# A change to a kernel

A Trainium2 kernel in raw Bass. Each change is traced through the code before it is run; then its result is given, and at the end why.

## The inputs

From the reference program:

~~~python
D_MODEL = 1024
BATCH = 1
SEQ = 1024
DEPTH = 1
HEAD_DIM = 64
Q_BLOCK = 128
EPS = 1e-6
A_HEADS = 8
A_W = A_HEADS * HEAD_DIM
B_HEADS = 8
B_W = B_HEADS * HEAD_DIM
B_Q_RANK = 256
B_KV_RANK = 128
IDX_HEADS = 8
IDX_DIM = 32
IDX_TOPK_MAX = 256
C_GROUPS = ((128, 1), (512, 4), (2048, 16))
C_HEADS_PER_GROUP = 4
C_HEADS = C_HEADS_PER_GROUP * len(C_GROUPS)
C_W = C_HEADS * HEAD_DIM
IN_WIDTHS = (A_W, A_W, A_W, A_HEADS, A_W,
             B_Q_RANK, B_KV_RANK, IDX_DIM, IDX_HEADS, B_W,
             C_W, C_W, C_W, C_W,
             D_MODEL, D_MODEL, D_MODEL)
D_IN = sum(IN_WIDTHS)
kernel_name = "hybrid_fox_dsa_dilated_gated"
F32 = jnp.float32
_drawn_inputs = setup_inputs
def setup_inputs(seed: int = 0) -> dict:
    key = jax.random.key(seed)
    ks = jax.random.split(key, 16)
    nrm = lambda k, shape, fan_in: jax.random.normal(k, shape, F32) * (fan_in ** -0.5)
    return {
        "x": jax.random.normal(ks[0], (BATCH, SEQ, D_MODEL), F32),
        "norm_g": 1.0 + 0.05 * jax.random.normal(ks[1], (DEPTH, D_MODEL), F32),
        "w_in": nrm(ks[2], (DEPTH, D_MODEL, D_IN), D_MODEL),
        "b_forget": 1.0 + 0.5 * jax.random.normal(ks[3], (DEPTH, A_HEADS), F32),
        "g_cq": 1.0 + 0.05 * jax.random.normal(ks[4], (DEPTH, B_Q_RANK), F32),
        "w_uq": nrm(ks[5], (DEPTH, B_Q_RANK, B_W), B_Q_RANK),
        "w_uq_idx": nrm(ks[6], (DEPTH, B_Q_RANK, IDX_HEADS * IDX_DIM), B_Q_RANK),
        "g_ckv": 1.0 + 0.05 * jax.random.normal(ks[7], (DEPTH, B_KV_RANK), F32),
        "w_ukv": nrm(ks[8], (DEPTH, B_KV_RANK, 2 * HEAD_DIM), B_KV_RANK),
        "w_a": nrm(ks[9], (DEPTH, A_W, D_MODEL), A_W),
        "w_b": nrm(ks[10], (DEPTH, B_W, D_MODEL), B_W),
        "w_c": nrm(ks[11], (DEPTH, C_W, D_MODEL), C_W),
        "w_o": nrm(ks[12], (DEPTH, D_MODEL, D_MODEL), D_MODEL),
        "final_g": 1.0 + 0.05 * jax.random.normal(ks[13], (D_MODEL,), F32),
    }
def setup_inputs(seed=0):
    import zlib
    import numpy as np
    out = dict(_drawn_inputs(seed))
    spreads = {}
    factors = {'g_ckv': 6.884}
    for name, (base, spread) in spreads.items():
        noise = np.random.default_rng([zlib.crc32(name.encode()), seed]).standard_normal(out[name].shape)
        drawn = base * np.exp(spread * noise) if base else spread * noise
        out[name] = __import__('jax').numpy.asarray(drawn.astype(out[name].dtype))
    for name, factor in factors.items():
        out[name] = (out[name] * factor).astype(out[name].dtype)
    return out
~~~

## The kernel

This version passes the check below. Parts that the changes do not touch are left out, as marked.

~~~python
from contextlib import ExitStack
import numpy as np
import concourse.bass as bass
from concourse import mybir
P = 128
D = 1024
T = 1024
KC = D // P
TB = T // P
HALF = 512
HD = 64
A_HEADS, B_HEADS, C_HEADS, IDX_HEADS = 8, 8, 12, 8
IDX_DIM = 32
TOPK = 256
PICKS = 6
BY_ACT = (4, 5)
EPS = 1e-6
SCALE = HD ** -0.5
C_GROUPS = ((128, 1), (512, 4), (2048, 16))
NEG = -1e30
CAUSAL = -1e38
WIDTHS = (("qa", 512), ("ka", 512), ("va", 512), ("fa", 8), ("za", 512), ("cq", 256), ("ckv", 128), ("kidx", 32),
          ("widx", 8), ("zb", 512), ("qc", 768), ("kc", 768), ("vc", 768), ("zc", 768), ("ga", D), ("gb", D), ("gc", D))
COL, at = {}, 0
# ... lines 25 to 29 left out
ALU = mybir.AluOpType
ACTF = mybir.ActivationFunctionType
RAW = 3
SPL = 3
EARLY = 1
RATE_B = 0.84
PTS = 4
LOW = 32
ROWS = P
PW = 432
NCH = {"a": 4, "b": 4, "c": 6}
def c_slope(h):
    return float(np.float32(2.0 ** (-8.0 * (h + 1) / C_HEADS)))
def build_plan():
    plan, uses, blocks = [], [0] * 4, []
    count = {"ring": 0, "tp": 0, "hs": 0, "S": 0, "L": 0, "unit": 0, "z": 0, "zt": 0, "qk": 0}
    tiles, unit_of_tp, units_seen, last_split = {}, [], [], {}
    def use(b):
        uses[b] += 1
        return b, uses[b] - 1
    def ring():
        count["ring"] += 1
        return use(2 + count["ring"] % 2)
    def nxt(name, n=1):
        count[name] += n
        return count[name] - n
    def step(kind, **kw):
        plan.append((kind, kw))
        return kw
    later, defer = [], [False]
    def flush_later():
        while later:
            later.pop(0)()
    soon = []
    def flush_soon():
        while soon:
            soon.pop(0)()
    def split(br, c):
        for t in range(2):
            z = step("z_split", c=c, th=t, zn=count["z"] - 2 + t, hs=nxt("hs"), br=br)
            last_split[br, t] = z["hs"]
    def shared(br, c):
        flush_soon()
        for th in range(2):
            share = ring()
            step("share", br=br, c=c, th=th, u=share)
            step("z_shared", br=br, c=c, th=th, zn=nxt("z"), share=share, held=last_split.get((br, th)))
        split(br, c)
    def tile_pieces(kind, c, src, chunks=KC, **kw):
        u = [use(0), use(1)]
        tiles[kind, c] = u
        def read(th):
            name = kind[0] if kind[0] in "zgw" else kind
            if name == "z":
                share = ring()
                step("share", br=kw["br"], c=c, th=th, u=share)
                step("z", c=c, u=u, th=th, zn=nxt("z"), zt=nxt("zt"), share=share, held=last_split.get((kw["br"], th)), **kw)
                if th:
                    soon.append(lambda: split(kw["br"], c))
                    if not defer[0]:
                        flush_soon()
            elif kind == "ea":
                step("z_early", c=c, u=u, th=th, zt=nxt("zt"))
            else:
                if name in ("qa", "ka"):
                    kw["n"] = nxt("qk")
                step(name, c=c, u=u, th=th, **kw)
        for base in range(0, chunks, 4):
            nk = min(4, chunks - base)
            last = base + nk == chunks
            blocks.append(dict(kind=kind, nk=nk, c=c, base=base, last=last, done=u[1]))
            n = len(blocks) - 1
            for th in range(2):
                step("block", n=n, base=base, nk=nk, u=u[th], th=th, first=base == 0, last=last, src=src)
                if last:
                    later.append(lambda th=th: read(th))
                    if not defer[0]:
                        flush_later()
                yield
    def tile(*args, **kw):
        for _ in tile_pieces(*args, **kw):
            pass
    fill, owed = [], [0.0]
    def pump(pieces):
        flush_soon()
        owed[0] += pieces
        while owed[0] >= 1 and fill:
            owed[0] -= 1
            flush_later()
            try:
                next(fill[0])
            except StopIteration:
                fill.pop(0)
                owed[0] += 1
        if not fill:
            owed[0] = 0.0
    def flush():
        while fill:
            pump(1)
        flush_later()
        flush_soon()
    picking = [("bit", n) for n in range(32)] + [("bound", 0), ("above", 0), ("above", 1), ("count", 0), ("equal", 0), ("equal", 1)]
    picking += [(kind, i) for i in range(2, TB) for kind in ("ties", "mask")]
    def pick():
        if picking:
            kind, n = picking.pop(0)
            step(kind, n=n)
    def pair_run(units, before, rate):
        n = len(units)
        defer[0] = True
        for s in range(n + 2):
            for f in before.get(s, []):
                f()
            def logits():
                x = units[s]
                x["slots"] = 2 if x["W"] > HALF else 1
                x.update(S=nxt("S", x["slots"]), L=nxt("L", 2), unit=nxt("unit"))
                units_seen.append(x)
                plan.append(("logits", x))
            def turn(x, groups):
                for g in x["groups"][groups]:
                    g.update(use=ring(), tp=nxt("tp"))
                    unit_of_tp.append(x)
                step("turn", unit=x, groups=groups)
            between = s < n and s >= 1 and units[s - 1]["W"] > HALF
            if s < n and not between:
                logits()
            if s >= 2:
                units[s - 2]["pv"] = ring()
                plan.append(("pv", units[s - 2]))
            if 1 <= s <= n:
                x = units[s - 1]
                parts = [(hh, c) for hh in range(2) for c in range(x["W"] // P)]
                x["groups"] = [dict(parts=parts[g0:g0 + 4]) for g0 in range(0, len(parts), 4)]
                if between:
                    turn(x, slice(0, 2))
                    logits()
                    turn(x, slice(2, None))
                else:
                    turn(x, slice(0, None))
            if s < n:
                plan.append(("exp", units[s]))
                if units[s]["br"] == "c" and s % 2 == 1:
                    pick()
            x = units[min(s, n - 1)]
            if x["br"] == "b" and s == 0:
                next(fill[0])
                owed[0] = 0.5
            elif x["br"] != "b" and s >= n:
                pump(1 if s == n else 0)
            elif x["br"] == "a" and x["ch"] == NCH["a"] - 1:
                pump(1 if x["b"] >= 3 else 0)
            elif x["br"] == "c" and x["ch"] in (0, NCH["c"] - 1):
                pump(1.25 if x["ch"] == 0 else 1.5)
            else:
                pump(2 * rate)
            flush_later()
        defer[0] = False
    def attend(br, after):
        units, before = [], {}
        for ch in range(NCH[br]):
            def next_fill(ch=ch):
                if br != "c" or ch:
                    flush()
                    fill.extend(qkv(br, ch + 1) if ch + 1 < NCH[br] else after())
            def v_turns(ch=ch):
                for half in range(2):
                    tiles["V" + br, ch, half] = ring()
                    step("v_turn", br=br, ch=ch, half=half, use=tiles["V" + br, ch, half])
            at = len(units)
            before.setdefault(at, []).append(next_fill)
            if br == "c" and ch == 0:
                before.setdefault(2, []).append(lambda: step("gates"))
                before.setdefault(4, []).append(lambda: step("gate_sums", u=[ring(), ring()]))
                before.setdefault(6, []).append(lambda: step("gate_split"))
            before.setdefault(at + 1, []).append(v_turns)
            if br == "a":
                for i in range(4):
                    def bcast(h=2 * ch + i % 2, th=i // 2):
                        tiles["negc", h, th] = ring()
                        step("c_bcast", h=h, th=th, u=tiles["negc", h, th])
                    before.setdefault(at - 5 + i if ch else (0, 0, 2, 3)[i], []).append(bcast)
            for b in range(TB):
                W = {0: P * min(b + 1, 2), 1: P * (b % 2 + 1), 2: P}[ch // 2] if br == "c" else P * (b + 1)
                units.append(dict(br=br, ch=ch, b=b, W=W))
        pair_run(units, before, 0.8)
    def qkv(br, ch):
        return [tile_pieces(w + br, ch, "h") for w in "qkv"]
    def share_turns(br):
        for half in range(2):
            step("share_turn", br=br, half=half, use=ring(), hs=nxt("hs"))
    def merge(br):
        n = NCH[br]
        early = EARLY if br == "a" else 0
        for c in range(early, n):
            for piece, _ in enumerate(tile_pieces("z" + br, c, "h", br=br)):
                if early and c == early + 2 and piece == 0:
                    later.append(lambda: shared(br, 0))
                    if not defer[0]:
                        flush_later()
                yield
        yield from tile_pieces("g" + br, 0, "h", br=br)
        for c in range(KC):
            ahead = {KC - 3: (KC - 2, KC - 1), KC - 2: (), KC - 1: ()} if br == "b" else {KC - 1: ()}
            for g in ahead.get(c, (c + 1,)):
                yield from tile_pieces("g" + br, g, "h", br=br)
            for th, _ in enumerate(tile_pieces("w" + br, c, "y", chunks=n, br=br, gate=tiles["g" + br, c])):
                if br == "b" and c >= KC - 3:
                    step("m_split", chunk=2 * (c - KC + 3) + th)
                yield
    step("phase", name="x")
    def x_pair(first, kp):
        step("x_turn", parts=[(2 * kp, first, 2), (2 * kp + 1, first, 2)], use=use(kp), hs=nxt("hs"))
    def x_turns(chunks):
        for kc in chunks:
            step("x_turn", parts=[(kc, TB // 2, 4)], use=use(kc % 4), hs=nxt("hs"))
    def turn_back(half, parts, free=None):
        for i, part in enumerate(parts):
            a = step("back", half=half, part=part, use=use(i % 4) if free else ring())
            if part < 3:
                a["hs"] = nxt("hs")
    def tokens(tb, chunks=range(KC)):
        step("tokens", tb=tb, chunks=chunks)
    step("x_norm", blocks=(0, 1))
    for kp in range(KC // 2):
        step("nat_split", part=kp)
        x_pair(0, kp)
    step("x_norm", blocks=(2, 3))
    tokens(0)
    step("x_norm", blocks=(4, 5))
    tokens(1, range(0, 4))
    for kp in range(KC // 2):
        x_pair(2, kp)
    tokens(1, range(4, KC))
    step("x_norm", blocks=(6, 7))
    step("token_norm", tb=0)
    tokens(2)
    x_turns(range(0, 4))
    step("token_norm", tb=1)
    tokens(3, range(0, 4))
    x_turns(range(4, KC))
    step("token_norm", tb=2)
    tokens(3, range(4, KC))
    step("split_ahead")
    step("token_norm", tb=3)
    tokens(4)
    step("token_norm", tb=4)
    tokens(5)
    turn_back(0, range(4), free=True)
    step("token_norm", tb=5)
    for tb in (6, 7):
        tokens(tb)
        step("token_norm", tb=tb)
    step("pw_split")
    fill.extend(qkv("c", 0) + qkv("c", 1))
    for parts in ((0, 1), (2, 3)):
        pump(1)
        turn_back(1, parts)
    low = {}
    def project(kind, c, th):
        step(kind, c=c, th=th, u=ring(), hs=nxt("hs"))
        low[kind, c] = count["hs"]
    pump(1)
    for th in range(2):
        project("i_q", 0, th)
    for h in range(2):
        step("i_stage", h=h, low=low["i_q", 0])
    pump(1)
    step("b_k", u=[ring(), ring()], hs=nxt("hs", 2))
    step("b_v", u=[ring()])
    pump(1)
    for h in range(IDX_HEADS):
        beside = [lambda: None, lambda: project("b_q", h // 2, h % 2), lambda: None, lambda: pump(1),
                  lambda: project("i_q", 1, h - 1) if h in (1, 2) else None,
                  lambda: pump(1) if h == IDX_HEADS - 1 else None]
        for i, other in zip(reversed(range(2, TB)), beside):
            step("i_dots", h=h, i=i, S=nxt("S"), n=h * 6 + TB - 1 - i)
            other()
        if h + 2 < IDX_HEADS:
            step("i_stage", h=h + 2, low=low["i_q", (h + 2) // 4])
    step("phase", name="c")
    attend("c", lambda: qkv("a", 0) + [merge("c")])
    step("phase", name="c_stats")
    for g in range(3):
        for half in range(2):
            step("stat_turn", g=g, half=half, use=ring())
    pump(1)
    step("stat_back", use=ring())
    defer[0] = True
    pump(1)
    share_turns("c")
    defer[0] = False
    step("phase", name="c_merge")
    while fill:
        pump(1)
        a = next(a for kind, a in reversed(plan) if kind == "block")
        b = blocks[a["n"]]
        if a["th"] == 0 and (b["kind"] == "gc" or b["base"] == 0 and (b["kind"] == "wc" or b["c"] in (2, 4))):
            pick()
    flush()
    assert not picking
    step("phase", name="a")
    attend("a", lambda: [tile_pieces("ea", c, "h") for c in range(EARLY)] + [merge("a")])
    step("phase", name="b")
    defer[0] = True
    next(fill[0])
    share_turns("a")
    pair_run([dict(br="b", ch=ch, b=b, W=(b + 1) * P) for ch in range(NCH["b"]) for b in range(TB)], {}, RATE_B)
    flush()
    step("phase", name="b_merge")
    fill.append(merge("b"))
    pump(2)
    share_turns("b")
    flush()
    step("phase", name="o")
    first_wo = len(blocks)
    for half in range(2):
        for cc in range(KC):
            blocks.append(dict(kind="wo", nk=4, c=cc, half=half))
    step("final", first=first_wo, uses=list(uses), S=count["S"])
    return plan, blocks, dict(unit_of_tp=unit_of_tp, units=units_seen, tiles=tiles, first_wo=first_wo)
def hybrid_layer_kernel(nc, x, norm_g, w_in, b_forget, g_cq, w_uq, w_uq_idx, g_ckv, w_ukv, w_a, w_b, w_c, w_o, final_g,
                        out):
    plan, blocks, info = build_plan()
    tiles, units = info["tiles"], info["units"]
    with ExitStack() as ctx:
        def sb(name, shape, dt=F32, es=ctx):
            return es.enter_context(nc.sbuf_tensor(name, shape, dt))
        def psum(name, cols):
            return ctx.enter_context(nc.psum_tensor(name, [P, cols], F32))
        def sem(name):
            return ctx.enter_context(nc.semaphore(name))
# ... lines 362 to 382 left out
        def at(kib, name, shape, dt=F32):
            with ExitStack() as es:
                if kib:
                    sb(name + "_below", [P, int(kib * 256)], F32, es)
                return sb(name, shape, dt, es)
# ... lines 388 to 403 left out
        Y = {"c": at(0, "yc", [P, 6, T]), "a": at(0, "ya", [P, 4, T]), "b": at(64, "yb", [P, 4, T])}
        Q = {"c": [at(k, f"qc{k}", [P, T]) for k in (24, 36)],
             "a": [at(k, f"qa{k}", [P, 2, T], F32R) for k in (80, 16)]}
        K = {"c": [at(k, f"kc{k}", [P, T]) for k in (28, 40)],
             "a": [at(k, f"ka{k}", [P, 2, T], F32R) for k in (88, 56)]}
        V = {"c": [at(k, f"vc{k}", [P, TB, P]) for k in (32, 44)], "a": [at(k, f"va{k}", [P, TB, P]) for k in (68, 24)],
             "b": at(96, "vb", [P, TB, HD])}
        VT = {"c": at(48, "vtc", [P, T]), "a": at(72, "vta", [P, T])}
        PR = {"c": at(52, "pc", [P, 2, 2 * P]), "a": at(28, "pa", [P, 2, T]), "b": at(32, "pb", [P, 2, T])}
        PT = {"c": at(54, "ptc", [P, 4, 4, P]), "a": at(36, "pta", [P, 4, 4, P]), "b": at(40, "ptb", [P, 4, 4, P])}
# ... lines 414 to 424 left out
        YH = {"c": at(0, "ych", [P, 6, T], F32R), "a": at(0, "yah", [P, 4, T], F32R), "b": at(64, "ybh", [P, 4, T], F32R)}
        YL = {"c": at(24, "ycl", [P, 6, T], F32R), "a": at(16, "yal", [P, 4, T], F32R), "b": at(0, "ybl", [P, 4, T], F32R)}
# ... lines 427 to 437 left out
        qb_dram = nc.dram_tensor("qb_scratch", [B_HEADS // 2, 2, P, T], F32R, kind="Internal").ap()
        kb_dram = nc.dram_tensor("kb_scratch", [P, 2, T], F32R, kind="Internal").ap()
        vb_dram = nc.dram_tensor("vb_scratch", [P, TB, HD], F32, kind="Internal").ap()
        m_dram = nc.dram_tensor("merged_scratch", [KC, P, T], F32, kind="Internal").ap()
# ... lines 442 to 474 left out
        def full(eng, u):
            eng.wait_ge(bank_full[u[0]], u[1] + 1)
        def freed(eng, u):
            eng.wait_ge(bank_free[u[0]], u[1] + 1)
        def claim(pe, u):
            if u[1]:
                pe.wait_ge(bank_free[u[0]], u[1])
        def phase_end(eng, name, k):
            if name == "pool":
                eng.sem_inc(ended[name], 1)
            else:
                eng.drain().then_inc(ended[name], 1)
            if name != "pe":
                for other in ended:
                    if other != name:
                        eng.wait_ge(ended[other], k)
        def block_done(eng, n):
            if blocks[n]["last"]:
                full(eng, blocks[n]["done"])
            else:
                eng.wait_ge(w_used, sum(not b["last"] for b in blocks[:n + 1]))
        loads, arrived = [], [0] * RAW
        for n, b in enumerate(blocks):
            rows = slice(b.get("base", 0) * P, (b.get("base", 0) + b["nk"]) * P)
            kind, c = b["kind"], b["c"]
            def cols(w, col, width=P):
                return w[rows, col:col + width].rearrange("(k p) c -> p k c", p=P)
# ... lines 502 to 507 left out
            arrived[n % RAW] += 16 * len(src)
            loads.append((src, arrived[n % RAW]))
        def v_tokens(br, ch, t, b):
            g = ch // 2 if br == "c" else 0
            if g == 1:
                return t.rearrange("q (x r) -> q r x", r=4)[:, b // 2, (b % 2) * P:(b % 2 + 1) * P]
            return t[:, b * P:(b + 1) * P]
        def score_of(i):
            o = P * i * (i + 1) // 2
            return score[:, o:o + P * (i + 1)]
        def wo_of(half, cc):
            return wo_hl[half][:, (cc + KC // 2) % KC]
        def gate_of(br, c, th):
            if br == "b" and c == KC - 1:
                return last_gate[:, th * HALF:(th + 1) * HALF]
            return tm[:, 2 * (c % 2) + th, :]
        def logit_bias(u, hh):
            if u["br"] == "a":
                return negc[(2 * u["ch"] + hh) % 4][:, 0:u["W"]]
            if u["br"] == "b":
                return score_of(u["b"])
            return bmc[:, hh, 0:P] if u["ch"] // 2 == 2 else bmc[:, hh, 2 * P - u["W"]:2 * P]
        def stats_of(u, hh):
            if u["br"] == "c":
                h4 = 2 * (u["ch"] % 2) + hh
                return stat[:, u["ch"] // 2, u["b"], 0, h4:h4 + 1], stat[:, u["ch"] // 2, u["b"], 1, h4:h4 + 1]
            k, h = (u["L"] + hh) % 8, 2 * u["ch"] + hh
            return nmax[:, k:k + 1], den[:, u["b"], h:h + 1]
        def slot_of(u, hh):
            if u["slots"] == 2:
                return u["S"] + hh, slot[(u["S"] + hh) % 2][:, 0:u["W"]]
            return u["S"], slot[u["S"] % 2][:, hh * HALF:hh * HALF + u["W"]]
        def last_slot(u):
            return u["S"] + u["slots"] - 1
        steps = {}
        for kind, a in plan:
            steps.setdefault(kind, []).append(a)
        last_low = {"w" + br: max(z["hs"] for z in steps["z_split"] if z["br"] == br) + 1 for br in "cab"}
        mix_base = {"a": 0, "b": 2 * KC}
# ... lines 547 to 556 left out
        def turned_room(eng, grp):
            if grp["tp"] >= PTS:
                full(eng, info["unit_of_tp"][grp["tp"] - PTS]["pv"])
# ... lines 560 to 594 left out
            def then(ins):
                chain[0] += 1
                ins.then_inc(pool_consts, 1)
                pool.wait_ge(pool_consts, chain[0])
# ... lines 599 to 618 left out
            def load_first_sums(branches):
                for c in range(2):
                    pool.wait_ge(m_stored[c], 16 * (KC // 2) * branches)
                    pool.dma_start(ms[:, c, :], m_dram[c]).then_inc(m_loaded[c], 16)
            def load_q(ch, half):
                src = qb_dram[ch].rearrange("t p x -> p t x")[:, :, half * HALF:(half + 1) * HALF]
                pool.dma_start(qb[:, half], src).then_inc(qb_in[half], 16)
# ... lines 626 to 711 left out
        def _(pe):
            def split_product(out_, wh, wl, mh, ml, start, stop):
                pe.matmul(out_, wh, mh, start=start, stop=False)
                pe.matmul(out_, wh, ml, start=False, stop=False)
                return pe.matmul(out_, wl, mh, start=False, stop=stop)
            k = 0
            for kind, a in plan:
# ... lines 719 to 809 left out
                elif kind == "i_dots":
# ... lines 811 to 817 left out
                    W = (a["i"] + 1) * P
# ... lines 819 to 843 left out
                            for u in tiles[w + br, a["ch"]]:
# ... lines 845 to 944 left out
                elif kind == "final":
                    pe.wait_ge(slot_free, a["S"])
                    for half in range(2):
                        if half == 0:
                            order = [(cc, tb) for cc in range(KC) for tb in range(TB)]
                        else:
                            order = [(cc, tb) for tb in range(TB) for cc in range(KC)]
                        for cc, tb in order:
                            if half == 0 and tb == 0:
                                pe.wait_ge(m_low, cc + 1)
# ... lines 955 to 969 left out
        def _(act):
            A = nc.scalar.activation
            chain = [0]
            done = [0]
            def then(ins):
                chain[0] += 1
                ins.then_inc(act_chain, 1)
                act.wait_ge(act_chain, chain[0])
# ... lines 978 to 991 left out
            def split_nat(j):
                kk = slice(2 * j, 2 * j + 2)
                act.wait_ge(nat_in[j], 48)
                A(pw_hl[:, kk, 0, :], pw_raw[:, kk, :], ACTF.Copy).then_inc(nat_high, 1)
            k = counted = 0
            for kind, a in plan:
# ... lines 998 to 1005 left out
                    def root(i):
                        act.wait_ge(var_ready, i + 1)
                        A(rstd[:, 1, i:i + 1], rstd[:, 0, i:i + 1], ACTF.Sqrt).then_inc(root_ready, 1)
# ... lines 1009 to 1093 left out
                elif kind == "i_dots":
# ... lines 1095 to 1097 left out
                    W = (a["i"] + 1) * P
# ... lines 1099 to 1175 left out
                elif kind == "bit":
                    act.wait_ge(cand_ready, a["n"] + 1)
                    for j in BY_ACT:
                        W = P * (j + 3)
# ... lines 1180 to 1254 left out
        def _(dve):
# ... lines 1256 to 1258 left out
            def then(ins):
                chain[0] += 1
                ins.then_inc(dve_chain, 1)
                dve.wait_ge(dve_chain, chain[0])
# ... lines 1263 to 1275 left out
            def next_bit(n):
                if n == 0:
                    dve.wait_ge(pool_causal, PICKS)
                    for j in range(PICKS):
                        W = P * (j + 3)
# ... lines 1281 to 1294 left out
            def count(j, op):
                W = P * (j + 3)
                return v.tensor_scalar(idle_out8[:, 0:W] if W <= 6 * P else idle_out[:, 0:W], score_of(j + 2),
                                       cand[:, j:j + 1].bitcast(F32), None, op, ALU.add, accum_out=val[:, j:j + 1])
            def low_of(dst, src, hi):
                v.tensor_tensor(dst, src, hi.bitcast(F32), ALU.subtract).then_inc(low_ready, 1)
            def zero_rows(rows):
                v.tensor_scalar(rows[:].rearrange("p (i t) -> p i t", t=P), ident[0:ROWS, :].unsqueeze(1).to_broadcast(
                    [ROWS, TB, P]), 0.0, None, ALU.mult).then_inc(rows_zero, 1)
            def spread(to, heads):
                d = to.shape[2]
                then(v.tensor_copy(to[:], ident[0:ROWS, 0:heads].unsqueeze(2).to_broadcast([ROWS, heads, d])))
                v.tensor_copy(to[LOW:LOW + heads], ident[LOW:LOW + heads, LOW:LOW + heads].unsqueeze(2).to_broadcast(
                    [heads, heads, d])).then_inc(sel_ready, 1)
            def m_split_low(cc):
                dve.wait_ge(m_high, cc + 1)
                v.scalar_tensor_tensor(hs[:, 1, cc, :], mT[:, cc, :], 0.25, hs[:, 0, cc, :].bitcast(F32), ALU.mult,
                                       ALU.subtract).then_inc(m_low, 1)
            k = 0
            for kind, a in plan:
# ... lines 1315 to 1318 left out
                    if a["name"] == "x":
                        dve.wait_ge(pool_consts, 2)
                        zero_rows(rowsT)
                        spread(sel, A_HEADS)
                    if a["name"] == "c_stats":
                        zero_rows(shareC)
                        spread(selC, C_HEADS)
                    if a["name"] == "b":
                        dve.wait_ge(pool_consts, 16)
                elif kind == "x_norm":
                    def variance(i):
                        dve.wait_ge(ssq_ready, i + 1)
                        v.tensor_scalar(rstd[:, 0, i:i + 1], ssq[:, i:i + 1], 1.0 / D, EPS, ALU.mult, ALU.add).then_inc(
                            var_ready, 1)
                    first, last = a["blocks"]
                    variance(first)
                    for i in a["blocks"]:
                        if i < last:
                            variance(i + 1)
                        dve.wait_ge(root_ready, i + 1)
                        then(v.reciprocal(rstd[:, 2, i:i + 1], rstd[:, 1, i:i + 1]))
                        v.tensor_scalar(xn[:, i, :], xn[:, i, :], rstd[:, 2, i:i + 1], None, ALU.mult).then_inc(x_scaled, 1)
                    dve.wait_ge(consts_in, 48)
                elif kind == "nat_split":
                    j = a["part"]
                    if j % 2 == 0:
                        kk = slice(2 * j, 2 * j + 2)
                        dve.wait_ge(nat_high, j + 1)
                        v.tensor_tensor(pw_hl[:, kk, 1, :], pw_raw[:, kk, :], pw_hl[:, kk, 0, :].bitcast(F32),
                                        ALU.subtract).then_inc(nat_low[0], 1)
                elif kind == "split_ahead":
                    split_low(SPL)
                elif kind == "token_norm":
                    tb = a["tb"]
                    src = banks8[tb % 4]
                    dve.wait_ge(rms_sq, 2 * tb + 2)
                    for r, width in enumerate((256, 128)):
                        v.tensor_scalar(moments[:, 1, tb, r:r + 1], moments[:, 0, tb, r:r + 1], 1.0 / width, EPS, ALU.mult,
                                        ALU.add).then_inc(rms_var, 1)
                    v.tensor_copy(kidx_nat[:, tb, :].rearrange("p (q d) -> p q d", q=4),
                                  src[:, 384:416].unsqueeze(1).to_broadcast([P, 4, IDX_DIM])).then_inc(tok_free, 1)
                    v.tensor_copy(nat[:, tb, :], src[:, 416:432]).then_inc(tok_free, 1)
                    if tb == 0:
                        for s in nat_low:
                            dve.wait_ge(s, 2)
                    dve.wait_ge(rms_root, tb + 1)
                    then(v.reciprocal(moments[:, 3, tb, :], moments[:, 2, tb, :]))
                    for r, cols in enumerate((slice(0, 256), slice(256, 384))):
                        v.tensor_scalar(low_nat[:, tb, cols], src[:, cols], moments[:, 3, tb, r:r + 1], None,
                                        ALU.mult).then_inc(tok_free, 1)
                elif kind == "back":
                    half, part, u = a["half"], a["part"], a["use"]
                    ts = slice(half * HALF, (half + 1) * HALF)
                    if part < 3:
                        hl = ckv_hl if part == 2 else cq_hl[:, :, part, :]
                        dve.wait_ge(high_ready, a["hs"] + 1)
                        v.scalar_tensor_tensor(hl[:, 1, ts], bank[u[0]][:], gq[:, part:part + 1], hl[:, 0, ts].bitcast(F32),
                                               ALU.mult, ALU.subtract).then_inc(low_ready, 1)
                        dve.wait_ge(low_ready, a["hs"] + 1)
                        dve.sem_inc(bank_free[u[0]], 1)
                    else:
                        dve.wait_ge(kidx_high, half + 1)
                        v.tensor_tensor(kidx_hl[64:128, ts], bank[u[0]][64:128, :], kidx_hl[64:128, ts].bitcast(F32),
                                        ALU.subtract).then_inc(kidx_low, 1)
                        dve.wait_ge(kidx_low, half + 1)
                        dve.sem_inc(bank_free[u[0]], 1)
                elif kind == "x_turn":
                    dve.wait_ge(high_ready, a["hs"] + 1)
                    b = a["use"][0]
                    for part, (kc, first, n) in enumerate(a["parts"]):
                        ts = slice(first * P, (first + n) * P)
                        ins = v.scalar_tensor_tensor(hs[:, 1, kc, ts], bank[b][:, part * n * P:(part + 1) * n * P],
                                                     gn[:, kc:kc + 1], hs[:, 0, kc, ts].bitcast(F32), ALU.mult,
                                                     ALU.subtract)
                    ins.then_inc(bank_free[b], 1)
                    if a["hs"] == 2 * KC - 1:
                        for x_turn in steps["x_turn"]:
                            freed(dve, x_turn["use"])
                        dve.sem_inc(low_ready, 2 * KC)
                elif kind == "block":
                    if a["th"] == 0:
                        split_low(min(a["n"] + SPL, info["first_wo"] + KC // 2))
                elif kind == "gates":
                    dve.wait_ge(bias_in, 16)
                    v.tensor_tensor(f_sum[:], fnat, f_bias[:, 0:1, :].to_broadcast([P, TB, A_HEADS]), ALU.add).then_inc(
                        forget_sum, 1)
                    dve.wait_ge(forget_sum, 1)
                    dve.wait_ge(forget_log, 1)
                    v.scalar_tensor_tensor(fnat, f_sum[:], 0.0, f_log[:], ALU.min, ALU.subtract).then_inc(gates_ready, 1)
                elif kind == "gate_sums":
                    for u in a["u"]:
                        freed(dve, u)
                    v.tensor_tensor_scan(f_cum[:], f_raw[:], f_raw[:], 0.0, ALU.add, ALU.min).then_inc(cum_ready, 1)
                elif kind == "gate_split":
                    dve.wait_ge(cum_high, 1)
                    v.tensor_tensor(rowsT[LOW:LOW + A_HEADS, :], f_cum[:], rowsT[0:A_HEADS, :].bitcast(F32),
                                    ALU.subtract).then_inc(cum_low, 1)
                elif kind in ("qa", "ka"):
                    th, ts = a["th"], slice(a["th"] * HALF, (a["th"] + 1) * HALF)
                    t = (Q if kind == "qa" else K)["a"][a["c"] % 2]
                    dve.wait_ge(qk_high, a["n"] + 1)
                    v.scalar_tensor_tensor(t[:, 1, ts], bank[th][:], SCALE if kind == "qa" else 1.0, t[:, 0, ts].bitcast(F32),
                                           ALU.mult, ALU.subtract).then_inc(bank_free[th], 1)
                elif kind == "b_k":
                    for th, u in enumerate(a["u"]):
                        ts = slice(th * HALF, (th + 1) * HALF)
                        dve.wait_ge(high_ready, a["hs"] + th + 1)
                        low_of(iq_hl[1][:, 1, ts], bank[u[0]][:], iq_hl[1][:, 0, ts])
                    for th, u in enumerate(a["u"]):
                        dve.wait_ge(low_ready, a["hs"] + th + 1)
                        dve.sem_inc(bank_free[u[0]], 1)
                elif kind in ("b_q", "i_q"):
                    c, th, u = a["c"], a["th"], a["u"]
                    ts = slice(th * HALF, (th + 1) * HALF)
                    dve.wait_ge(high_ready, a["hs"] + 1)
                    if kind == "b_q":
                        v.scalar_tensor_tensor(bq_hl[1][:, ts], bank[u[0]][:], qs[:, c:c + 1], bq_hl[0][:, ts].bitcast(F32),
                                               ALU.mult, ALU.subtract).then_inc(low_ready, 1)
                    else:
                        low_of(iq_hl[c][:, 1, ts], bank[u[0]][:], iq_hl[c][:, 0, ts])
                    dve.wait_ge(low_ready, a["hs"] + 1)
                    dve.sem_inc(bank_free[u[0]], 1)
                elif kind == "i_dots":
                    W, i = (a["i"] + 1) * P, a["i"]
                    dve.wait_ge(slot_free, a["S"] + 1)
                    w = wnat[:, i, a["h"]:a["h"] + 1]
                    if a["h"] == 0:
                        v.tensor_scalar(score_of(i), relu_t[:, a["n"] % 2, 0:W], w, None, ALU.mult).then_inc(relu_used, 1)
                    else:
                        dve.wait_ge(relu_used, a["n"] - 5)
                        v.scalar_tensor_tensor(score_of(i), relu_t[:, a["n"] % 2, 0:W], w, score_of(i), ALU.mult,
                                               ALU.add).then_inc(relu_used, 1)
                    if a["h"] == IDX_HEADS - 1:
                        dve.wait_ge(relu_used, a["n"] + 1)
                        dve.sem_inc(score_done, 1)
                elif kind == "logits":
                    for hh in range(2):
                        slope = 2.0 ** (-(2 * a["ch"] + hh + 1)) if a["br"] == "b" else 1.0
                        s, o = slot_of(a, hh)
                        dve.wait_ge(slot_full, s + 1)
                        if a["br"] == "a" and a["b"] in (0, 4):
                            freed(dve, tiles["negc", 2 * a["ch"] + hh, a["b"] // 4])
                        if a["br"] == "c" and a["b"] == 0:
                            dve.wait_ge(bias_ready, 2 * a["ch"] + hh + 1)
                        if a["br"] == "a":
                            diagonal = o[:, a["W"] - P:a["W"]]
                            then(v.tensor_tensor(diagonal, diagonal, tri_b[:], ALU.add))
                        v.tensor_tensor_reduce(o, o, logit_bias(a, hh), -slope, 0.0, ALU.add, ALU.min,
                                               stats_of(a, hh)[0]).then_inc(logit_ready, 1)
                elif kind == "bit":
                    next_bit(a["n"])
                    dve.wait_ge(cand_ready, a["n"] + 1)
                    for j in range(PICKS):
                        if j not in BY_ACT:
                            then(count(j, ALU.is_lt))
                elif kind == "bound":
                    next_bit(32)
                    then(v.tensor_scalar(above, bits, 0xFFFF, None, ALU.bitwise_and))
                    then(v.tensor_scalar(above, above, 1.0, None, ALU.add))
                    then(v.tensor_scalar(carry, above, 16, None, ALU.logical_shift_right))
                    then(v.tensor_scalar(keep, bits, 16, None, ALU.logical_shift_right))
                    then(v.tensor_tensor(carry, carry, keep, ALU.add))
                    then(v.tensor_scalar(above, above, 0xFFFF, None, ALU.bitwise_and))
                    then(v.scalar_tensor_tensor(above, carry, 16, above, ALU.logical_shift_left, ALU.bitwise_or))
                    then(v.tensor_scalar(keep, bits, 31, None, ALU.logical_shift_right))
                    v.tensor_copy(cand, bits)
                    then(v.tensor_copy(carry, above))
                    v.copy_predicated(cand, keep, above)
                    then(v.copy_predicated(carry, keep, bits))
                elif kind in ("above", "equal"):
                    for j in range(PICKS):
                        if j % 2 == a["n"]:
                            then(count(j, ALU.is_gt))
                    if kind == "equal" and a["n"]:
                        then(v.tensor_scalar(need, val, -1.0, float(TOPK), ALU.mult, ALU.add))
                elif kind == "count":
                    own = slice(BY_ACT[0], BY_ACT[-1] + 1)
                    then(v.tensor_scalar(keep[:, own], val[:, own], TOPK - 0.5, None, ALU.is_gt))
                    then(v.copy_predicated(cand[:, own], keep[:, own], carry[:, own]))
                    then(v.tensor_scalar(above, cand, 0x7F800000, None, ALU.bitwise_and))
                    then(v.scalar_tensor_tensor(cand.bitcast(F32), above.bitcast(F32), 0.0, cand.bitcast(F32), ALU.is_gt,
                                                ALU.mult))
                elif kind == "ties":
                    i, j, W = a["n"], a["n"] - 2, P * (a["n"] + 1)
                    edge, t = cand[:, j:j + 1].bitcast(F32), ties[:, 0:W]
                    then(v.tensor_scalar(t, score_of(i), edge, None, ALU.is_equal))
                    then(v.tensor_tensor_scan(t, t, t, 0.0, ALU.add, ALU.max))
                    then(v.tensor_scalar(t, t, need[:, j:j + 1], None, ALU.is_gt))
                elif kind == "mask":
                    i, j, W = a["n"], a["n"] - 2, P * (a["n"] + 1)
                    edge, t = cand[:, j:j + 1].bitcast(F32), ties[:, 0:W]
                    then(v.scalar_tensor_tensor(t, score_of(i), edge, t, ALU.is_equal, ALU.mult))
                    then(v.scalar_tensor_tensor(score_of(i), score_of(i), edge, t, ALU.is_lt, ALU.add))
                    dve.wait_ge(pool_srow, 1)
                    then(v.scalar_tensor_tensor(score_of(i), score_of(i), NEG, srow[:, T - W:T], ALU.mult, ALU.add))
                elif kind == "stat_back":
                    freed(dve, a["use"])
                    nm = [natS[:, :, g, 0, :] for g in range(3)]
                    dn = [natS[:, :, g, 1, :] for g in range(3)]
                    then(v.tensor_tensor(mxS[:], nm[0], nm[1], ALU.min))
                    then(v.tensor_tensor(mxS[:], mxS[:], nm[2], ALU.min))
                    for g in range(3):
                        ins = v.tensor_tensor(eS[:, g], mxS[:], nm[g], ALU.subtract)
                    ins.then_inc(share_diff, 1)
                    dve.wait_ge(share_exp, 1)
                    for g in range(3):
                        then(v.tensor_tensor(wS[:, g], eS[:, g], dn[g], ALU.mult))
                    then(v.tensor_tensor(wS[:, 0], wS[:, 0], wS[:, 1], ALU.add))
                    then(v.tensor_tensor(wS[:, 0], wS[:, 0], wS[:, 2], ALU.add))
                    then(v.reciprocal(wS[:, 1], wS[:, 0]))
                    for g in range(3):
                        then(v.tensor_tensor(shareN[:, :, g, :], eS[:, g], wS[:, 1], ALU.mult))
                    dve.sem_inc(share_ready, 1)
                elif kind == "share_turn":
                    br, u = a["br"], a["use"]
                    n, rows, ts = C_HEADS if br == "c" else A_HEADS, shares[br], slice(a["half"] * HALF, (a["half"] + 1) * HALF)
                    if br != "c" and a["half"] == 0:
                        dve.wait_ge(slot_free, last_S[br, NCH[br] - 1] + 1)
                        v.reciprocal(den[:], den[:]).then_inc(share_ready, 1)
                    dve.wait_ge(high_ready, a["hs"] + 1)
                    low_of(rows[LOW:LOW + n, ts], bank[u[0]][0:n, :], rows[0:n, ts])
                    dve.wait_ge(low_ready, a["hs"] + 1)
                    dve.sem_inc(bank_free[u[0]], 1)
                elif kind == "z":
                    br, c, th = a["br"], a["c"], a["th"]
                    ts = slice(th * HALF, (th + 1) * HALF)
                    z = tm[:, 2 * th, :]
                    dve.wait_ge(z_tanh, a["zt"] + 1)
                    v.scalar_tensor_tensor(z, z, 1.0, bank[th][:], ALU.add, ALU.mult).then_inc(bank_free[th], 1)
                    freed(dve, a["u"][th])
                    sh = a["share"]
                    full(dve, sh)
                    then(v.tensor_tensor(z, z, bank[sh[0]][:], ALU.mult))
                    dve.sem_inc(bank_free[sh[0]], 1)
                    v.tensor_tensor(tm[:, 2 * th + 1, :], z, Y[br][:, c, ts], ALU.mult).then_inc(z_mul, 1)
                elif kind == "z_early":
                    c, th = a["c"], a["th"]
                    y, z = Y["a"][:, c, th * HALF:(th + 1) * HALF], tm_early[:, th, :]
                    dve.wait_ge(z_tanh, a["zt"] + 1)
                    v.scalar_tensor_tensor(z, z, 1.0, bank[th][:], ALU.add, ALU.mult).then_inc(bank_free[th], 1)
                    freed(dve, a["u"][th])
                    freed(dve, last_pv["a", c])
                    v.tensor_tensor(y, y, z, ALU.mult).then_inc(early_done, 1)
                elif kind == "z_shared":
                    br, c, th, sh = a["br"], a["c"], a["th"], a["share"]
                    full(dve, sh)
                    if a["held"] is not None:
                        dve.wait_ge(low_ready, a["held"] + 1)
                    v.tensor_tensor(tm[:, 2 * th + 1, :], Y[br][:, c, th * HALF:(th + 1) * HALF], bank[sh[0]][:],
                                    ALU.mult).then_inc(z_mul, 1)
                    dve.wait_ge(z_mul, a["zn"] + 1)
                    dve.sem_inc(bank_free[sh[0]], 1)
                elif kind == "z_split":
                    br, c, th = a["br"], a["c"], a["th"]
                    ts = slice(th * HALF, (th + 1) * HALF)
                    dve.wait_ge(high_ready, a["hs"] + 1)
                    low_of(YL[br][:, c, ts], tm[:, 2 * th + 1, :], YH[br][:, c, ts])
                elif kind == "w":
                    br, c, th = a["br"], a["c"], a["th"]
                    ts = slice(th * HALF, (th + 1) * HALF)
                    full(dve, a["u"][th])
                    freed(dve, a["gate"][th])
                    gate, so_far = gate_of(br, c, th), ms[:, c % 2, ts]
                    if br == "c":
                        if c >= 2:
                            dve.wait_ge(m_stored[c % 2], 16 * (c // 2))
                        v.scalar_tensor_tensor(so_far, gate, 1.0, bank[th][:], ALU.add, ALU.mult).then_inc(bank_free[th], 1)
                    else:
                        v.scalar_tensor_tensor(gate, gate, 1.0, bank[th][:], ALU.add, ALU.mult).then_inc(bank_free[th], 1)
                        freed(dve, a["u"][th])
                        dve.wait_ge(m_loaded[c % 2], 16 * ((KC // 2 if br == "b" else 0) + c // 2 + 1))
                        v.tensor_tensor(mT[:, c, ts] if br == "b" else so_far, so_far, gate, ALU.add).then_inc(mixed, 1)
                elif kind == "m_split":
                    m_split_low(a["chunk"])
                elif kind == "final":
                    for cc in range(KC):
                        if cc >= KC - 2:
                            m_split_low(cc)
                        split_low(a["first"] + cc + 1)
                    split_low(a["first"] + 2 * KC)
                    dve.wait_ge(xo_in, 16 * TB)
# ... lines 1600 to 1613 left out
_INS = ["x", "norm_g", "w_in", "b_forget", "g_cq", "w_uq", "w_uq_idx", "g_ckv", "w_ukv", "w_a", "w_b", "w_c", "w_o",
        "final_g"]
_OUTS = [((1, T, D), "float32")]
def kernel(**inputs):
# ... lines 1618 to 1623 left out
    for name in _INS:
        a = _np.ascontiguousarray(inputs[name])
        arrays[f"in_{name}_dram"] = a
        args.append(nc.dram_tensor(f"in_{name}_dram", a.shape, _mybir.dt.from_np(a.dtype), kind="ExternalInput").ap())
    for i, (shape, dtype) in enumerate(_OUTS):
        dt = _mybir.dt.from_np(_np.dtype(dtype))
        args.append(nc.dram_tensor(f"out_{i}_dram", shape, dt, kind="ExternalOutput").ap())
# ... lines 1631 to 1634 left out
~~~

## The check

Each version is built for the chip and then run in the instruction-level simulator with its race detector on. The run must end, and the outputs must be finite and agree with the reference within bounds. A version can fail by a data race, a semaphore race, a deadlock, NaN or inf, wrong values, a read of memory that it has not written, or a refusal by the build. The simulator fills memory that was never written with NaN and refuses most reads of bytes that still belong to an earlier tile.

## Change 1, to the kernel above

~~~diff
--- before.py
+++ after.py
@@ -178,7 +178,7 @@
             elif x["br"] != "b" and s >= n:
                 pump(1 if s == n else 0)
             elif x["br"] == "a" and x["ch"] == NCH["a"] - 1:
-                pump(1 if x["b"] >= 3 else 0)
+                pump(1 if s % TB >= 3 else 0)
             elif x["br"] == "c" and x["ch"] in (0, NCH["c"] - 1):
                 pump(1.25 if x["ch"] == 0 else 1.5)
             else:
@@ -209,7 +209,8 @@
                         tiles["negc", h, th] = ring()
                         step("c_bcast", h=h, th=th, u=tiles["negc", h, th])
                     before.setdefault(at - 5 + i if ch else (0, 0, 2, 3)[i], []).append(bcast)
-            for b in range(TB):
+            order = (0, 7, 1, 6, 2, 5, 3, 4) if br == "a" else range(TB)
+            for b in order:
                 W = {0: P * min(b + 1, 2), 1: P * (b % 2 + 1), 2: P}[ch // 2] if br == "c" else P * (b + 1)
                 units.append(dict(br=br, ch=ch, b=b, W=W))
         pair_run(units, before, 0.8)
~~~

### Trace

1. Hunk 1: the pump test for the last chunk of branch a uses `s % TB` in place of `x["b"]`. Hunk 2: for br "a", b runs 0,7,1,6,2,5,3,4, so W runs 128,1024,256,896,384,768,512,640. This touches the two logit slots, the PT groups, the ring banks 2 and 3, `negc`, `den` and `nmax`. The other branches keep `range(TB)`.

2. Does hunk 1 alter pacing? That branch is reached with s < n, so x is `units[s]`. The old b was s % 8. The pump calls occur at the same s: 24..26 give 0 and 27..31 give 1. No change.

3. Slots, with S counted from the branch's start: unit 0 takes one (S=0), unit 1 takes two (S=1,2), unit 2 takes one (S=3). `slot_of` uses S and S+hh modulo 2, with waits on running counts. Mixed widths also arise at b=3 to 4 and at a chunk boundary 7 to 0. `nxt("S", x["slots"])` follows issue order, so the counts stay consistent.

4. Could the PT ring of four deadlock? Unit 1 has 16 parts, so four groups; unit 0 has two parts, one group. Unit 1's groups have tp 1..4, counted from the branch's start. The group with tp=4 waits for the pv of the unit owning tp 0, which is unit 0. At s=2 the plan adds `pv` of unit 0 before any `turn` of unit 1. In the between case (W > 512), turn(0:2), logits and turn(2:) all follow that pv. Every unit has at most four groups, so tp-4 always belongs to an earlier unit whose pv is already planned. No cycle.

5. `nmax` is indexed by L % 8 and L still grows by 2 per unit. `den` is indexed by b and h, a permutation. `v_turns` is at at+1, while the first pv of the chunk is at at+2. The definitions of `last_pv` and `last_S` are left out; no guess is made.

6. Who supplies `negc`? `logit_bias` returns `negc[...][:, 0:u["W"]]`. The wait is `if a["b"] in (0, 4): freed(dve, tiles["negc", ..., a["b"] // 4])`: b=0 covers columns 0..511 and b=4 covers 512..1023. In the old order b=4 was the first block with W > 512. Now b=7 reads all 1024 columns at position 1, with the th=1 wait only at position 7.

7. Is the th=1 half written by then anyway? For ch 0, `(0, 0, 2, 3)[i]` puts c_bcast h0/th0 and h1/th0 at s=0, h0/th1 at s=2 and h1/th1 at s=3. Unit 1's logits are added at s=1, as units[0] has W=128 and is not "between". So for heads 0 and 1 the Vector reduction over `o` and `negc[:, 0:1024]` precedes both th=1 broadcasts.

8. Is it an unordered overlap or a firm early read? The DVE stream has no c_bcast branch, and GpSimd cannot read PSUM, as the Trainium skill's PSUM page says. The bank is therefore drained by ScalarE. ScalarE's `exp` of unit 1, needing Vector's `logit_ready`, is planned at s=1, before c_bcast at s=2. The skill gives that queue as strict FIFO. The read thus comes before the write on every schedule: stale bytes, not a coin toss.

9. Later chunks: bcasts at at-5..at-2, reader at at+1. Three steps of ring uses lie between. PE's `claim` of a reused bank waits for `bank_free`, which includes the broadcast's increment, and the logits' `slot_full` then reaches Vector. The missing wait looks covered transitively there. Chunk 0 is the fault.

10. What do those bytes hold? The `negc` placement is left out. The printed layout reuses the same KiB ranges across phases (`V["c"]` at 44, `VT["c"]` at 48, `PR["c"]` at 52, with branch a at other offsets), so finite leftovers from branch c are likely; a never-written place would hold the NaN fill instead. The true values are cumulative log forget gates, growing over 1024 tokens, so leftovers displace the logits strongly. Blocks 7, 6 and perhaps others of heads 0 and 1 are hit: block 6 (s=3) reads 896 columns, also with no explicit wait, though h0 may have been filled by then.

11. Weighing: certain on every schedule is block 7's premature read of `negc` columns 512..1023 for heads 0 and 1. No hang or build refusal follows. The early read is ordered before the write, so finite wrong values rank first, then an unwritten read or a race report. Forecast: the last tokens come out wrong.

Verdict before the run: it gives wrong values (chance of passing: 3 in 100).

### Result

The version read memory that it had not written, or went out of bounds.

~~~text
RuntimeError: Attempt to read data for sbuf tensor negc44 (id: 136) accessed memory that's potentially conflicting with
  - ycl (line 358, 
~~~

## Trying a fix

Steps 6 to 8 found this fault. The tensor read, `negc44` (id 136), is likely a `negc` buffer, and `ycl` is branch c's `YL`, spanning KiB 24 to 48, still owning the unfilled half. The message is cut after "line 358,". Both broadcast place and wait need moving.

~~~diff
--- before.py
+++ after.py
@@ -209,5 +209,5 @@
                         tiles["negc", h, th] = ring()
                         step("c_bcast", h=h, th=th, u=tiles["negc", h, th])
-                    before.setdefault(at - 5 + i if ch else (0, 0, 2, 3)[i], []).append(bcast)
+                    before.setdefault(at - 5 + i if ch else (0, 0, 1, 1)[i], []).append(bcast)
             order = (0, 7, 1, 6, 2, 5, 3, 4) if br == "a" else range(TB)
             for b in order:
@@ -1458,6 +1458,6 @@
                         s, o = slot_of(a, hh)
                         dve.wait_ge(slot_full, s + 1)
-                        if a["br"] == "a" and a["b"] in (0, 4):
-                            freed(dve, tiles["negc", 2 * a["ch"] + hh, a["b"] // 4])
+                        if a["br"] == "a" and a["b"] in (0, TB - 1):
+                            freed(dve, tiles["negc", 2 * a["ch"] + hh, a["b"] // (TB - 1)])
                         if a["br"] == "c" and a["b"] == 0:
                             dve.wait_ge(bias_ready, 2 * a["ch"] + hh + 1)
~~~

Both second-half broadcasts now precede `logits` of block 7 in the plan, and Vector waits for them there; blocks 6, 5 and 4 follow in its queue. Four ring uses then meet at s=1, but each claim follows frees planned earlier, so no cycle is expected. The larger risk is left-out waits that are likely keyed to block 4 or 7, such as those for keys, `V` halves, `last_pv` or buffer reuse. Chance of passing: 64 in 100.

The patched version passed the check.

The run confirms that the two hunks together pass; neither was tested alone, and the patched version was not run on a chip. It cures the fault and keeps the new order, giving up only the spread of the second-half broadcasts over s=2 and s=3. "Four ring uses then meet at s=1" undercounts: `turn` of unit 0 adds a fifth. The tensor's role and the left-out waits were guesses: the placement of `negc` and the code that carries out `c_bcast` are not printed.

## Why change 1 failed

The rule that decides the case is stated by the check: most reads of bytes that still belong to an earlier tile are refused. The range given for `YL["c"]` follows from 6 × 1024 × 4 bytes = 24 KiB. The refused columns are likely 512 to 1023.

In the passing kernel b=4, the first block wider than 512, waited for th=1 at s=4, after the broadcasts planned at s=2 and s=3. The wait alone would stand ahead of work planned later. A chip would also be harmed: its logits would use stale bytes.

The trace in hindsight. Steps 6 to 8 found the premature read. Step 10 went wrong: it noted that "finite leftovers from branch c are likely" and followed their numerical effect, and step 11 ranked "finite wrong values" first. The check refuses such a read, so the run stops there and no output is compared.

Reuse of the space was step 10's own premise, and it points to a refused read. The placement list also prints `ycl`, which the step did not cite beside V, VT and PR.

Step 9 closes later chunks with "looks covered transitively", resting on bank reuse that it did not count through. The patched version keeps those placements but adds the b=7 wait in every chunk, so its pass does not test that claim. Not run: later chunks with the b=7 wait missing.

To carry over. When blocks are reordered, find the first block that reads each separately produced part, and check both the planned producer and the wait keyed to a block number. If the early read falls on bytes that still belong to an earlier tile, forecast the checker's refusal, which meets most such reads, rather than wrong values. Space that the same tensor has already filled is a different case.
